# A change to a kernel

A Trainium2 kernel in raw Bass. Each change is traced through the code before it is run; then its result is given, and at the end why.

## The inputs

From the reference program:

~~~python
D_MODEL = 1024
BATCH = 1
SEQ = 256
DEPTH = 2
N_A = DEPTH // 2
N_B = DEPTH - N_A
N_META = 16
POOL_WINDOWS = (2, 4, 8, 16)
N_POOL_GROUPS = len(POOL_WINDOWS)
POOL_GROUP_DIM = D_MODEL // N_POOL_GROUPS
MAX_WINDOW = max(POOL_WINDOWS)
N_HEADS = 8
QK_NOPE_DIM = 128
QK_ROPE_DIM = 64
V_HEAD_DIM = 128
Q_LORA_RANK = 384
KV_LORA_RANK = 256
ROPE_THETA = 10000.0
ATTN_SCALE = (QK_NOPE_DIM + QK_ROPE_DIM) ** -0.5
Q_BLOCK = 128
N_EXPERT_GROUPS = 4
EXPERTS_PER_GROUP = 8
N_EXPERTS = N_EXPERT_GROUPS * EXPERTS_PER_GROUP
TOP_K_IN_GROUP = 2
D_EXPERT = 256
MOE_GROUP_ROWS = 256
RMS_EPS = 1e-6
NEG_INF = -1e30
D_FF = 2816
NORM_EPS = 1e-6
NSA_HEADS = 8
NSA_KV_HEADS = 2
NSA_GROUP = NSA_HEADS // NSA_KV_HEADS
NSA_HEAD_DIM = 64
CMP_BLOCK = 32
CMP_STRIDE = 16
SEL_BLOCK = 64
SEL_TOPK = 16
WINDOW = 512
FORCE_SCORE = 1e4
SSD_HEADS = 16
SSD_HEAD_DIM = 64
SSD_D_INNER = SSD_HEADS * SSD_HEAD_DIM
SSD_GROUPS = 2
SSD_STATE = 128
SSD_CONV = 4
SSD_CHUNK = 128
SSD_NORM_EPS = 1e-5
def setup_inputs(seed=0):
    out = dict(first_inputs(seed))
    for name, value in second_inputs(seed + 1).items():
        if name != "x":
            out[name + "_2"] = value
    return out
def setup_inputs(seed=0):
    import zlib
    import numpy as np
    out = dict(_drawn_inputs(seed))
    spreads = {}
    factors = {'b_q_norm': 3.362,
     'router_g_bias': 3.202,
     'a_cmp_pe_k_2': 191.128,
     'a_cmp_pe_v_2': 8.0,
     'c_w1_2': 8.0,
     'c_w2_2': 8.0,
     'c_ln_b_2': 5.739,
     'c_k_k_2': 7.438}
    for name, (base, spread) in spreads.items():
        noise = np.random.default_rng([zlib.crc32(name.encode()), seed]).standard_normal(out[name].shape)
        drawn = base * np.exp(spread * noise) if base else spread * noise
        out[name] = __import__('jax').numpy.asarray(drawn.astype(out[name].dtype))
    for name, factor in factors.items():
        out[name] = (out[name] * factor).astype(out[name].dtype)
    return out
~~~

## The kernel

This version passes the check below. Parts that the changes do not touch are left out, as marked.

~~~python
import math
from contextlib import ExitStack
import numpy as np
import concourse.bass as bass
from concourse import mybir
F32 = mybir.dt.float32
ALU = mybir.AluOpType
ACT = mybir.ActivationFunctionType
AX = mybir.AxisListType.X
P = 128
D = 1024
KT = D // P
SEQ = 256
# ... lines 14 to 22 left out
ROPE = 64
# ... lines 24 to 32 left out
CAP = 32
# ... lines 34 to 37 left out
HD = 64
# ... lines 39 to 50 left out
RC = 32
N_RC = SEQ // RC
QW = D // 4
# ... lines 54 to 56 left out
GATE_LORA = 160
C_ID, C_ONE, C_CAUSAL, C_TRI, C_ROT, C_HEAD = 0, 128, 256, 384, 512, 640
# ... lines 59 to 61 left out
C_IOTA = C_RWK + 2 * RC
C_HSEL = C_IOTA + 8
# ... lines 64 to 81 left out
    inv = (np.float32(10000.0) ** (-np.arange(0, ROPE, 2, dtype=np.float32) / np.float32(ROPE))).astype(np.float32)
# ... lines 83 to 103 left out
UNIT = 2048
# ... lines 105 to 166 left out
def unit_order():
# ... lines 168 to 172 left out
    def matrix(name):
        rows, nk, n, wide = MATRICES[name]
        for j, (c, cw) in enumerate(strips(name)):
            plan.append((name, j, rows, nk * cw))
# ... lines 177 to 188 left out
    for j in range(2):
        plan.append(("cmp_w1", j, P, CMP_BLOCK * HD))
    for name in ("ab_xbc", "ab_z"):
        matrix(name)
# ... lines 193 to 202 stand in the diff
def layout(i):
    a = {"h0": np.concatenate([i["meta_tokens"], i["x"][0]], axis=0).T.reshape(KT, P, L1).transpose(1, 0, 2).reshape(-1),
         "vectors": np.concatenate([np.asarray(i[n]).reshape(-1)[RW_COLS if n in BY_RW_COLS else slice(None)].reshape(-1, P) for n, _ in VECTORS]).T.reshape(-1),
         "constants": constants().reshape(-1),
# ... lines 207 to 240 left out
    def at(self, n):
        return self.sem, self.base + n
    def one(self):
        self.given += 1
        return self.sem, 1
    def dma(self):
        self.given += 16
        return self.sem, 16
    def now(self):
        return self.sem, self.given
# ... lines 251 to 255 left out
        self.units, at = [], {}
# ... lines 257 to 270 left out
        self.slot, self.before, self.turn = [], [], []
        used, turns = [s - SLOTS for s in range(SLOTS)], [0] * (SLOTS + EXTRA)
        for u, (name, _, _, _) in enumerate(self.units):
# ... lines 274 to 282 left out
    def take(self, name, i=0):
        assert self.units[self.taken][:2] == (name, i), (self.units[self.taken], name, i)
        self.taken += 1
        return self.taken - 1
    def free(self, u, at):
        self.freed_by[u] = at
    def arrived(self, u):
        return self.loaded[self.slot[u]], 16 * self.turn[u]
    def buf(self, u):
        _, _, rows, n = self.units[u]
        if self.slot[u] < SLOTS:
            return self.W[0:rows, self.slot[u], 0:n]
        return self.extra[0:rows, self.slot[u] - SLOTS, 0:n]
# ... lines 296 to 308 left out
        self.nc, self.ins = nc, ins
        self.signals, self.spare, self.stage = {}, [], 0
        self.h = nc.alloc_sbuf_tensor("h", [P, KT, L1], F32)
        self.xn = nc.alloc_sbuf_tensor("xn", [P, KT, L1], F32)
# ... lines 313 to 317 left out
        self.ps = nc.alloc_psum_tensor("ps", [P, 8, 512], F32)
        self.small = nc.alloc_sbuf_tensor("small", [P, 8], F32)
        self.eps = nc.alloc_sbuf_tensor("eps", [P, len(EPS)], F32)
        self.dve_step, self.act_step = Signal(nc, "dve_step"), Signal(nc, "act_step")
    def sig(self, name):
        if name not in self.signals:
            self.signals[name] = self.spare.pop() if self.spare else Signal(self.nc, name)
        return self.signals[name].begin()
# ... lines 326 to 333 left out
    def con(self, at, n=P):
        return self.cst[:, at:at + n]
    def col(self, name, i=0, n=1):
        at = VEC_AT[name] + i
        return self.vec[:, at:at + n]
def link(eng, signal, instruction):
    instruction.then_inc(*signal.one())
    eng.wait_ge(*signal.now())
def rms_norm(K, src, dst, gain, eps=1e-6, add_to=None, factor=1.0):
    nc = K.nc
    n, T = src.shape[1], src.shape[2]
    grow = factor ** -2
    squared_a, squared_v = K.sig("squared"), K.sig("squared_v")
    summed, rooted, scaled, inverse = K.sig("summed"), K.sig("rooted"), K.sig("scaled"), K.sig("inverse")
    with nc.Block() as block:
        @block.tensor
        def _(pe):
            for k in range(n):
                pe.wait_ge(*(squared_a, squared_v)[k % 2].at(k // 2 + 1))
                mm = nc.tensor.matmul(K.ps[:, 0, 0:T], K.con(C_ONE), K.sq[:, k, 0:T], start=k == 0, stop=k == n - 1)
            mm.then_inc(*summed.one())
# ... lines 355 to 368 left out
        def _(dve):
            for k in range(1, n, 2):
                nc.vector.tensor_tensor(K.sq[:, k, 0:T], src[:, k], src[:, k], ALU.mult).then_inc(*squared_v.one())
            dve.wait_ge(*rooted.at(1))
            link(dve, K.dve_step, nc.vector.reciprocal(K.rs[:, 1, 0:T], K.rs[:, 0, 0:T]))
            dve.wait_ge(*scaled.at(1))
            last = nc.vector.tensor_tensor(dst, dst, K.rs[:, 1:2, 0:T].to_broadcast([P, n, T]), ALU.mult)
            if add_to is not None:
                link(dve, K.dve_step, last)
                nc.vector.tensor_tensor(add_to, add_to, dst, ALU.add)
class Linear:
    def __init__(self, name, x, store, T=None, tiles=None, by="vector", after=None, onto=None, ready=None):
        self.ready = ready
        self.name, self.x, self.store, self.T, self.token_tiles, self.by, self.after, self.onto = name, x, store, T, tiles, by, after, onto
# ... lines 383 to 391 left out
        self.K, self.group = K, group
        self.loads = [(g, b) for g in group for b in range(len(g.loads))]
    def run(self, before={}, banks=8):
        K, nc, S = self.K, self.K.nc, self.K.stream
        made = K.sig("lin_made")
# ... lines 397 to 411 left out
            def _(sp):
                S.advance(sp)
# ... lines 414 to 452 left out
            def _(dve):
                before.get("vector", lambda dve: None)(dve)
                take(dve, "vector")
            @block.scalar
            def _(act):
                before.get("scalar", lambda act: None)(act)
                take(act, "scalar")
def load_all(K):
    nc, I = K.nc, K.ins
# ... lines 462 to 464 left out
        def _(sp):
            sp.dma_start(K.h[:].rearrange("p k t -> p (k t)"), I["h0"].rearrange("(p n) -> p n", p=P)).then_inc(*given.dma())
            sp.dma_start(K.vec[:], I["vectors"].rearrange("(p n) -> p n", p=P)).then_inc(*given.dma())
            sp.dma_start(K.cst[:], I["constants"].rearrange("(p n) -> p n", p=P)).then_inc(*given.dma())
            K.stream.advance(sp)
            sp.wait_ge(*given.now())
        @block.vector
        def _(dve):
            for i, e in enumerate(EPS):
                nc.vector.memset(K.eps[:, i:i + 1], e)
def pool_mixer(K):
    nc, I = K.nc, K.ins
# ... lines 477 to 480 left out
        S = K.stream
# ... lines 482 to 484 left out
        pooled = K.sig("pooled")
        made, stored = K.sig("tile_made"), K.sig("tile_stored")
        S.free(w_unit, made.at(KT))
        S.free(c_unit, pooled.at(POOL_G))
        block = ctx.enter_context(nc.Block())
        @block.sync
        def _(sp):
            S.advance(sp)
# ... lines 493 to 515 left out
        def _(pe):
            pe.wait_ge(*S.arrived(w_unit))
            for g in range(POOL_G):
                pe.wait_ge(*pooled.at(g + 1))
                for m in range(gt):
                    for k in range(gt):
                        mm = nc.tensor.matmul(K.ps[:, g * gt + m, 0:L1], wg[:, g * gt + k, m * P:(m + 1) * P], K.sq[:, g * gt + k],
                                              start=k == 0, stop=k == gt - 1)
                    mm.then_inc(*made.one())
# ... lines 525 to 530 left out
def moe(K, layer):
    nc, S = K.nc, K.stream
    with ExitStack() as ctx:
        def sb(name, shape, dt=F32):
            return ctx.enter_context(nc.sbuf_tensor(f"{name}_{layer}", shape, dt))
# ... lines 536 to 538 left out
        S.extra = sb("w_extra", [P, EXTRA, UNIT])
# ... lines 540 to 554 left out
        block = ctx.enter_context(nc.Block())
        @block.sync
        def _(sp):
            S.advance(sp)
        @block.tensor
        def _(pe):
            routing["tensor"](pe)
            pe.wait_ge(*counted.at(1))
            with pe.If(K.fullest(pe, count) > CAP):
                over_all["tensor"](pe)
            with pe.Else():
                in_slots["tensor"](pe)
        @block.scalar
        def _(act):
            routing["scalar"](act)
            act.wait_ge(*counted.at(1))
            with act.If(K.fullest(act, count) > CAP):
                over_all["scalar"](act)
            with act.Else():
                in_slots["scalar"](act)
        @block.vector
        def _(dve):
            routing["vector"](dve)
            dve.wait_ge(*counted.at(1))
            with dve.If(K.fullest(dve, count) > CAP):
                over_all["vector"](dve)
            with dve.Else():
                in_slots["vector"](dve)
        gu_done.given += KT * TURNS
        dn_done.given += 4 * TURNS
        S.extra = None
def route(K, layer, ctx, gate, pos, count, xt, counted, placed, priced, x_taken):
    nc, S_ = K.nc, K.stream
    nr = N_GROUPS + N_EXP
    def sb(name, shape):
        return ctx.enter_context(nc.sbuf_tensor(f"{name}_{layer}", shape, F32))
# ... lines 591 to 622 left out
        def take(n):
            i, half = divmod(n, 2)
            tn = Q_TILES_1[i][1]
            act.wait_ge(*x_turned.at(n + 1))
            return nc.scalar.copy(xt[0:tn, i, half * 512:(half + 1) * 512], K.ps[0:tn, n])
# ... lines 628 to 636 left out
        def do(ins):
            link(dve, K.dve_step, ins)
        v = nc.vector
        S = lambda a, b: small[:, :, a:b]
# ... lines 641 to 664 left out
        do(v.scalar_tensor_tensor(out=S(24, 32), in0=S(40, 48), scalar=NEG, in1=S(24, 32), op0=ALU.mult, op1=ALU.add))
# ... lines 666 to 700 left out
def experts_in_slots(K, layer, ctx, gate, pos, xt, placed, x_taken, gu, dn, gu_done, dn_done):
    nc, S = K.nc, K.stream
    ET = D_EXP // P
    def sb(name, shape):
        return ctx.enter_context(nc.sbuf_tensor(f"{name}_{layer}", shape, F32))
    sel, gated = sb("sel", [P, 2, 3, P]), sb("sel_gated", [P, 2, 3, P])
    xg = sb("xg", [P, 2, KT, P])
    spread = sb("spread", [P, 2, L1])
# ... lines 709 to 715 left out
    y_taken, back, added = s("y_out"), s("back"), s("added")
# ... lines 717 to 853 left out
    nc, S = K.nc, K.stream
# ... lines 855 to 860 left out
    sg = lambda name: Signal(nc, f"all_{name}_{layer}")
    turned, copied, gate_spread = sg("turned"), sg("copied"), sg("gate_spread")
# ... lines 863 to 937 left out
        def _(sp):
            sp.dma_start(out, K.h[:, :, 0:SEQ]).then_inc(*saved.dma())
            sp.wait_ge(*saved.now())
# ... lines 941 to 952 left out
    nc, S = K.nc, K.stream
# ... lines 954 to 974 left out
        hk_made, hq_made, sq_made, summed, rooted = K.sig("hk_made"), K.sig("hq_made"), K.sig("squared"), K.sig("summed"), K.sig("rooted")
# ... lines 976 to 979 left out
        s_made, s_ready, e_made, p_ready = K.sig("s_made"), K.sig("s_ready"), K.sig("e_made"), K.sig("p_ready")
        t_made, t_taken, pv_made, o_taken = K.sig("t_made"), K.sig("t_taken"), K.sig("pv_made"), K.sig("o_taken")
# ... lines 982 to 994 left out
        block = ctx.enter_context(nc.Block())
        @block.sync
        def _(sp):
            S.advance(sp)
# ... lines 999 to 1255 left out
        def _(dve):
            nc.vector.tensor_copy(K.h[:, :, 0:SEQ], K.xn[:, :, N_META:])
# ... lines 1258 to 1260 left out
        self.K, self.gain, self.grow = K, gain, factor ** -2
        self.made, self.squared, self.inverse = K.sig("out_made"), K.sig("out_rooted"), K.sig("out_inverse")
        self.scaled_v, self.scaled_a, self.turned = K.sig("out_scaled_v"), K.sig("out_scaled_a"), K.sig("out_turned")
# ... lines 1264 to 1269 left out
        nc, K = self.K.nc, self.K
# ... lines 1271 to 1278 left out
        nc, K = self.K.nc, self.K
# ... lines 1280 to 1288 left out
        nc, K = self.K.nc, self.K
# ... lines 1290 to 1299 left out
    nc, S = K.nc, K.stream
# ... lines 1301 to 1306 left out
        high, low = sb("ffn_wh", [P, parts, UNIT], F32R), sb("ffn_wl", [P, parts, UNIT], F32R)
# ... lines 1308 to 1313 left out
        x_high, x_split, squared, summed = K.sig("x_high"), K.sig("x_split"), K.sig("squared"), K.sig("squares_added")
        totalled, rooted = K.sig("summed"), K.sig("rooted")
        w_high, w_split, unit_done = K.sig("w_high"), K.sig("w_split"), K.sig("unit_done")
# ... lines 1317 to 1320 left out
        last = len(FF_ORDER) - 1
# ... lines 1322 to 1324 left out
        block = ctx.enter_context(nc.Block())
        @block.sync
        def _(sp):
            S.advance(sp)
# ... lines 1329 to 1401 left out
        def _(pool):
            pool.wait_ge(*squared.at(2))
            for j, w in enumerate((4, 2, 1)):
                if j:
                    pool.wait_ge(*summed.at(j))
                nc.gpsimd.tensor_tensor(sq[:, 0:w], sq[:, 0:w], sq[:, w:2 * w], ALU.add).then_inc(*summed.one())
# ... lines 1408 to 1478 left out
def branches(K, X, qkv, tv, xbc, z, cv, rows, dta, acs, joined):
    nc, S = K.nc, K.stream
    scale = HD ** -0.5
# ... lines 1482 to 1493 left out
    with ExitStack() as ctx:
        def sb(name, shape):
            return ctx.enter_context(nc.sbuf_tensor(name, shape, F32))
# ... lines 1497 to 1518 left out
        s_made, s_ready, e_made = K.sig("s_made"), K.sig("s_ready"), K.sig("e_made")
        t_made, t_taken, pv_made, o_taken = K.sig("t_made"), K.sig("t_taken"), K.sig("pv_made"), K.sig("o_taken")
# ... lines 1521 to 1528 left out
        block = ctx.enter_context(nc.Block())
        @block.sync
        def _(sp):
            S.advance(sp)
# ... lines 1533 to 1796 left out
    nc, S = K.nc, K.stream
    with ExitStack() as ctx:
        feat = ctx.enter_context(nc.sbuf_tensor(f"feat_{K.next()}", [P, n, SEQ], F32))
        made, taken, unit_done = K.sig("tile_made"), K.sig("tile_stored"), K.sig("unit_done")
# ... lines 1801 to 1804 left out
        block = ctx.enter_context(nc.Block())
        @block.sync
        def _(sp):
            S.advance(sp)
# ... lines 1809 to 1832 left out
        def _(act):
            post.scalar(act)
        @block.vector
        def _(dve):
            for m in range(n // 2):
                dve.wait_ge(*made.at(m + 1))
                to = place(feat, m)
                nc.vector.tensor_copy(to, K.ps[:, m % 4, :].rearrange("p (j t) -> p j t", j=to.shape[1])).then_inc(*taken.one())
            post.vector(dve)
def ssd_chunks(K, cv, z, dt, dta, acs, row, normw, joined):
# ... lines 1843 to 1845 left out
    with ExitStack() as ctx:
        def sb(name, shape):
            return ctx.enter_context(nc.sbuf_tensor(name, shape, F32))
# ... lines 1849 to 1854 left out
        made, taken = K.sig("tile_made"), K.sig("tile_stored")
# ... lines 1856 to 1877 left out
            def _(act):
                nc.scalar.activation(acs[:, 0, 1], acs[:, 0, 1], ACT.Exp)
                nc.scalar.activation(acs[:, 1, 2], acs[:, 1, 0], ACT.Exp).then_inc(*e_done.one())
                nc.scalar.activation(z[:], z[:], ACT.Silu)
# ... lines 1882 to 1903 left out
        made, s_ready, e_made, ready = K.sig("s_made"), K.sig("s_ready"), K.sig("e_made"), K.sig("p_ready")
        used, y_made, y_off = K.sig("t_made"), K.sig("pv_made"), K.sig("o_taken")
        with nc.Block() as block:
            @block.sync
            def _(sp):
                K.stream.advance(sp)
# ... lines 1910 to 1934 left out
            def _(act):
                for u in range(n):
                    act.wait_ge(*s_ready.at(u + 1))
                    nc.scalar.activation(seg[:, u % 2], seg[:, u % 2], ACT.Exp).then_inc(*e_made.one())
                act.wait_ge(*used.at(1))
                for c in range(2):
                    for g in range(SSD_GROUPS):
                        last = nc.scalar.activation(xd[:, c, g * 512:(g + 1) * 512], xs[:, c, g * 512:(g + 1) * 512], ACT.Square,
                                                    accum_out=ms[:, c, g, 0:1])
                link(act, K.act_step, last)
                nc.scalar.activation(ms[:, :, :, 1:2], ms[:, :, :, 0:1], ACT.Sqrt, bias=K.eps[:, 1:2], scale=1.0 / (HG * HD)).then_inc(*used.one())
            @block.vector
            def _(dve):
# ... lines 1948 to 1950 left out
                for u in range(n + 1):
# ... lines 1952 to 1960 left out
                    if u >= 1:
                        c, g, q = units[u - 1]
                        dve.wait_ge(*e_made.at(u))
                        v.tensor_tensor(seg[:, (u - 1) % 2], seg[:, (u - 1) % 2], cb[:, c, g:g + 1].to_broadcast([P, 4, P]), ALU.mult).then_inc(*ready.one())
                dve.wait_ge(*y_made.at(n))
                dve.wait_ge(*y_off.at(1))
                for c in range(2):
                    do(v.tensor_tensor(hp(xs[:, c]), hp(xs[:, c]), wide(row[:, 2]).to_broadcast([P, 16, HD]), ALU.mult))
                    for g in range(SSD_GROUPS):
                        part = xs[:, c, g * 512:(g + 1) * 512]
                        do(v.tensor_tensor(part, part, K.ps[:, 2 + 2 * c + g], ALU.add))
                        if c == 1:
                            tmp = xdd[:, g * 512:(g + 1) * 512]
# ... lines 1974 to 1978 left out
                do(v.reciprocal(ms[:, :, :, 0:1], ms[:, :, :, 1:2]))
                for c in range(2):
                    for g in range(SSD_GROUPS):
# ... lines 1982 to 1988 stand in the diff
    with ExitStack() as ctx:
        def sb(name, shape):
            return ctx.enter_context(nc.sbuf_tensor(name, shape, F32))
        v, g = sb("rw_v", [P, N_RC, QW]), sb("rw_g", [P, N_RC, QW])
        r = sb("rw_r", [P, KT, SEQ])
        y = by_chunk(flat(r))
        with ExitStack() as inner:
            def sbi(name, shape):
                return inner.enter_context(nc.sbuf_tensor(name, shape, F32))
            k, sg, a = (sbi(f"rw_{n}", [P, KT, SEQ]) for n in ("k", "sg", "a"))
            kp = sbi("rw_kp", [P, N_RC, QW])
            low = sbi("rw_low", [P, 2, SEQ])
            mix_v = flat(kp).rearrange("p (k t) -> p k t", t=SEQ)
            rwkv_projections(K, gain, r, k, sg, a, mix_v, low)
            ar = sbi("rw_ar", [P, KT, 2, SEQ])
# ... lines 2004 to 2020 stand in the diff
                for a in range(2):
                    mm = nc.tensor.transpose(at[:, a, s], y[:, 2 * m + s, a * P:(a + 1) * P], K.con(C_ID))
            return mm
        project_joined(K, turn, lambda feat, m: feat[:, :, 2 * RC * m:2 * RC * (m + 1)], KT, "c_w_o", post_gain)
def rwkv_projections(K, gain, r, k, sg, a, mix_v, low):
    nc = K.nc
    X = K.xn[:, :, 0:SEQ]
    with ExitStack() as ctx:
        def sb(name, shape):
            return ctx.enter_context(nc.sbuf_tensor(name, shape, F32))
# ... lines 2031 to 2036 left out
        def matrix(name, x, store, **more):
            return Linear(f"c_{name}", x, store, **more)
# ... lines 2039 to 2052 left out
        def vector(dve):
            nc.vector.tensor_tensor(xx[:, :, 1:], X[:, :, 0:SEQ - 1], X[:, :, 1:], ALU.subtract)
            link(dve, K.dve_step, nc.vector.tensor_scalar(xx[:, :, 0:1], X[:, :, 0:1], -1.0, None, ALU.mult))
            for i in MIX_ORDER:
                for kt in range(KT):
                    last = nc.vector.scalar_tensor_tensor(out=mix[i][:, kt], in0=xx[:, kt], scalar=K.col("c_mu_2", 8 * i + kt),
# ... lines 2059 to 2171 stand in the diff
                v_.tensor_tensor(ch(kk[:])[:, f], ch(k[:])[:, f], end, ALU.mult)
def rwkv_scores(K, bt, kt, rk, kend, ar, bp, kp, sc, bon):
    nc = K.nc
    bend = K.xn[:, :, 0:SEQ]
    turned, taken_v, taken_a = K.sig("t_made"), K.sig("taken_v"), K.sig("taken_a")
    made, masked = K.sig("tile_made"), K.sig("tile_stored")
    quad = lambda q: slice(q * RC, (q + 1) * RC)
    with nc.Block() as block:
        @block.tensor
        def _(pe):
            for n in range(8):
                src = (bend, kend)[n // 4]
                for s in range(2):
                    c = 2 * (n % 4) + s
                    for a in range(2):
                        at = s * QW + a * P
                        for q in range(4):
                            mm = nc.tensor.matmul(K.ps[quad(q), n, at:at + P], src[:, 4 * a + q, c * RC:(c + 1) * RC], K.con(C_ID), start=True, stop=True,
                                                  tile_position=(0, q * RC))
# ... lines 2191 to 2206 left out
            for c in range(N_RC):
                for f in range(KT):
                    at = c * 4 + f // 4 * 2
                    mm = nc.tensor.matmul(K.ps[quad(f % 4), 0, at:at + 2], rk[:, f, c * RC:(c + 1) * RC], K.con(C_HSEL, 2), start=True, stop=True,
                                          tile_position=(0, f % 4 * RC))
            mm.then_inc(*made.one())
        @block.scalar
        def _(act):
            for n in range(1, 8, 2):
                act.wait_ge(*turned.at(n + 1))
                nc.scalar.copy((bp, kp)[n // 4][:, 2 * (n % 4):2 * (n % 4) + 2], K.ps[:, n].rearrange("p (s n) -> p s n", s=2)).then_inc(*taken_a.one())
        @block.vector
        def _(dve):
            v = nc.vector
            for n in range(0, 8, 2):
                dve.wait_ge(*turned.at(n + 1))
                v.tensor_copy((bp, kp)[n // 4][:, 2 * (n % 4):2 * (n % 4) + 2], K.ps[:, n].rearrange("p (s n) -> p s n", s=2)).then_inc(*taken_v.one())
            for b in range(4):
                dve.wait_ge(*made.at(b + 1))
                for par in range(2):
                    of_u = K.ps[:, 4 * par + b].rearrange("p (u w j t) -> p u w j t", u=4, w=2, j=2)
                    to_u = sc[:, 8 * b:8 * b + 8].rearrange("p (u r) (w j) t -> p u r w j t", r=2, j=2)[:, :, par]
                    for j in range(2):
                        mask = K.con(C_RWK + j * RC, RC).rearrange("p (a b t) -> p a b t", a=1, b=1).to_broadcast([P, 4, 2, RC])
                        last = v.tensor_tensor(to_u[:, :, :, j], of_u[:, :, :, j], mask, ALU.mult)
# ... lines 2232 to 2261 stand in the diff
                for b in range(4):
                    if j:
                        pe.wait_ge(*taken.at(b + 1))
                    for c in (2 * b, 2 * b + 1):
                        for g in range(4):
                            at = c % 2 * QW + g * HD
                            for q in range(4):
                                R = slice(q * RC, (q + 1) * RC)
                                mm = nc.tensor.matmul(K.ps[R, b, at:at + HD], sc[R, 4 * c + g, 2 + j], v[R, c, g * HD:(g + 1) * HD], start=True, stop=True)
                    mm.then_inc(*made.one())
                for c in range(4 * j, 4 + 3 * j):
                    if j:
                        pe.wait_ge(*kv_taken.at(4))
                    for g in range(4):
                        a, par = divmod(g, 2)
                        at = c % 4 * P + a * HD
                        for q in range(4):
                            R = slice(q * RC, (q + 1) * RC)
# ... lines 2280 to 2283 left out
        def _(act):
            for j in range(2):
                for b in range(4):
                    act.wait_ge(*made.at(4 * j + b + 1))
                    nc.scalar.copy(nv[j][:, 2 * b:2 * b + 2], K.ps[:, b].rearrange("p (s n) -> p s n", s=2)).then_inc(*taken.one())
                for c in range(4 * j, 4 + 3 * j):
                    act.wait_ge(*kv_made.at(4 + 3 * j))
                    of_q = K.ps[:, 4:8, c % 4 * P:(c % 4 + 1) * P].rearrange("p q (a i) -> p q a i", a=2)
                    nc.scalar.copy(kv[c].rearrange("p (a q) i -> p q a i", q=4), of_q).then_inc(*kv_taken.one())
        @block.vector
        def _(dve):
# ... lines 2295 to 2309 stand in the diff
        S, Sd = (room2[:, j * KT * HD:(j + 1) * KT * HD].rearrange("p (f i) -> p f i", i=HD) for j in range(2))
        W, SA = room[:, 0:QW], room[:, QW:2 * QW]
        as_made, w_ready, sa_made, sa_ready = K.sig("s_made"), K.sig("s_ready"), K.sig("e_made"), K.sig("p_ready")
        sa_ready_a, rs_made = K.sig("sa_ready_a"), K.sig("rs_made")
        st_made, st_ready, y_made = K.sig("t_made"), K.sig("t_taken"), K.sig("pv_made")
        quad = lambda q: slice(q * RC, (q + 1) * RC)
# ... lines 2316 to 2320 left out
        block = ctx.enter_context(nc.Block())
        @block.tensor
        def _(pe):
            def read_state(c, j):
                tok = slice(c * RC, (c + 1) * RC)
# ... lines 2326 to 2358 left out
        def _(act):
            for c in range(N_RC):
                act.wait_ge(*sa_made.at(2 * c + 2))
                nc.scalar.copy(SA[:, P:2 * P], K.ps[:, 3, 0:P]).then_inc(*sa_ready_a.one())
        @block.vector
        def _(dve):
            vv = nc.vector
            for c in range(N_RC):
                if c:
                    dve.wait_ge(*as_made.at(c))
                    vv.tensor_tensor(of_g(W), of_par[:, :, :, 0], of_g(nv[0][:, c]), ALU.add).then_inc(*w_ready.one())
                    if c < N_RC - 1:
                        link(dve, K.dve_step, vv.tensor_tensor(Sd[:], S[:], cl[:, :, c:c + 1].to_broadcast([P, KT, HD]), ALU.mult))
                        vv.tensor_tensor(Sd[:], Sd[:], kv[c], ALU.add).then_inc(*K.dve_step.one())
# ... lines 2373 to 2375 left out
                if c:
                    dve.wait_ge(*rs_made.at(c))
                    vv.tensor_tensor(of_g(y[:, c]), of_par[:, :, :, 1], of_g(nv[1][:, c]), ALU.add).then_inc(*K.dve_step.one())
                    read = K.dve_step.now()
                if c < N_RC - 1:
# ... lines 2381 to 2383 left out
                    vv.tensor_tensor(by_aq(S), state, by_aq(Sd if c else kv[0]), ALU.add).then_inc(*st_ready.one())
                dve.wait_ge(*y_made.at(c + 1))
                if c:
# ... lines 2387 to 2393 stand in the diff
        def sb(name, shape):
# ... lines 2395 to 2401 stand in the diff
        heads = lambda ap: ap.rearrange("p (h d) -> p h d", d=HD)
        Y = heads(y.rearrange("p c n -> p (c n)"))
        V = heads(v[:].rearrange("p c n -> p (c n)"))
        TMP = heads(tmp)
        wide = lambda i: st[:, i].to_broadcast([P, n, HD])
# ... lines 2407 to 2414 stand in the diff
            nc.scalar.activation(st[:, 2], st[:, 1], ACT.Sqrt, bias=K.eps[:, 2:3], scale=1.0 / HD).then_inc(*sq_done.one())
        @block.vector
        def _(dve):
# ... lines 2418 to 2421 left out
            vv.tensor_tensor(Y, Y, wide(0), ALU.subtract).then_inc(*sq_in.one())
# ... lines 2423 to 2427 left out
            dve.wait_ge(*S.arrived(unit))
# ... lines 2429 to 2431 left out
                if j == 0:
                    do(last)
            last.then_inc(*scaled.one())
# ... lines 2435 to 2455 stand in the diff
    pool_mixer(K)
    rms_norm(K, K.h[:], K.xn[:], K.col("ffn_norm", 0, KT))
    moe(K, 0)
# ... lines 2459 to 2470 left out
def kernel(**inputs):
    import concourse.bacc as bacc
    from concourse.bass_utils import run_bass_kernel_spmd
    nc = bacc.Bacc("TRN2", target_bir_lowering=False, num_devices=1)
# ... lines 2475 to 2481 stand in the diff
~~~

## The check

Each version is built for the chip and then run in the instruction-level simulator with its race detector on. The run must end, and the outputs must be finite and agree with the reference within bounds. A version can fail by a data race, a semaphore race, a deadlock, NaN or inf, wrong values, a read of memory that it has not written, or a refusal by the build. The simulator fills memory that was never written with NaN and refuses most reads of bytes that still belong to an earlier tile.

## Change 1, to the kernel above

~~~diff
--- before.py
+++ after.py
@@ -193,10 +193,12 @@
     plan.extend(("ab_out", j, P, UNIT) for j in range(6))
     feed_forward("ffn2_0")
     feed_forward("ffn1_1")
-    for name in ("c_w_r", "c_w1", "c_a1", "c_g1", "c_w2", "c_a2", "c_w_k", "c_g2a", "c_g2b"):
+    for name in ("c_w_r", "c_w1", "c_a1", "c_g1", "c_w2", "c_a2", "c_w_k"):
         matrix(name)
     plan.extend(("c_w_v", j, P, UNIT) for j in range(4))
     plan.append(("ln_rows", 0, P, 2 * QW))
+    for name in ("c_g2a", "c_g2b"):
+        matrix(name)
     plan.extend(("c_w_o", j, P, UNIT) for j in range(4))
     feed_forward("ffn2_1")
     return plan
@@ -1982,7 +1984,7 @@
                         at = g * 512
                         last = v.scalar_tensor_tensor(out=joined[:, c, 512 + at:1024 + at], in0=xs[:, c, at:at + 512], scalar=ms[:, c, g, 0:1],
                                                in1=normw[:, at:at + 512], op0=ALU.mult, op1=ALU.mult)
-def rwkv(K, scratch, gain, post_gain):
+def rwkv(K, gain, post_gain):
     nc = K.nc
     flat = lambda buf: buf[:].rearrange("p f t -> p (f t)")
     by_chunk = lambda ap: ap.rearrange("p (c n) -> p c n", c=N_RC)
@@ -2004,17 +2006,17 @@
             kk = sbi("rw_kk", [P, KT, SEQ])
             cl = sbi("rw_cl", [P, KT, N_RC])
             bon = sbi("rw_bonus", [P, N_RC, 4])
-            rwkv_factors(K, low, mix_v, v, g, r, k, sg, a, kk, ar, cl)
+            rwkv_factors(K, mix_v, v, r, k, sg, a, kk, ar, cl)
             bp = sbi("rw_bp", [P, N_RC, QW])
             sc = sbi("rw_sc", [P, 32, 4, RC])
             rwkv_scores(K, a, k, r, kk, ar, bp, kp, sc, bon)
-            tm = flat(kk)[:, RC * RC:2 * RC * RC].rearrange("p (u t) -> p u t", t=RC)
+            tm = flat(kk)[:, RC * RC:2 * RC * RC].rearrange("p (t u) -> p u t", t=RC)
             nv = [by_chunk(flat(b)[:, 0:2 * D]) for b in (K.xn, K.sq)]
             kv = [(flat(k) if c < 4 else flat(a))[:, c % 4 * 512 + c // 4 * 512:(c % 4 + 1) * 512 + c // 4 * 512] for c in range(N_RC - 1)]
             kv = [x.rearrange("p (f i) -> p f i", i=HD) for x in kv]
-            rwkv_inverse(K, sc, v, kp, kv, tm, nv, scratch, flat(sg), flat(kk))
+            rwkv_inverse(K, sc, v, kp, kv, flat(kk)[:, RC * RC:2 * RC * RC], nv, flat(sg), flat(kk))
             rwkv_chunks(K, ar, cl, bp, kv, sc, tm, nv, y, flat(a), flat(sg))
-            rwkv_output(K, y, v, g, bon, flat(K.xn)[:, 0:2 * D])
+            rwkv_output(K, y, v, low, g, bon, flat(K.xn)[:, 0:2 * D])
         def turn(m):
             at = K.ps[:, m % 4].rearrange("p (a q s t) -> p a s q t", a=2, q=4, s=2)
             for s in range(2):
@@ -2059,113 +2061,114 @@
                                                           in1=X[:, kt], op0=ALU.mult, op1=ALU.add)
                 last.then_inc(*mix_made.one())
         project.run(before={"vector": vector})
-def rwkv_factors(K, low, mix_v, v, g, r, k, sg, a, kk, ar, cl):
+def rwkv_factors(K, mix_v, v, r, k, sg, a, kk, ar, cl):
     nc, S = K.nc, K.stream
     c1, c2 = K.sq[:, :, 0:SEQ], K.xn[:, :, 0:SEQ]
     ch = lambda ap: ap.rearrange("p f (c t) -> p f c t", t=RC)
-    squared, made, rooted = K.sig("squared"), K.sig("tile_made"), K.sig("rooted")
-    kk_in, cum, cum2, cexp = K.sig("s_ready"), K.sig("exp_asked"), K.sig("pooled"), K.sig("exp_done")
-    g_made, g_taken, v_made, v_unit = K.sig("lin_made"), K.sig("lin_stored_s"), K.sig("t_made"), K.sig("unit_done")
-    ga, gb = S.take("c_g2a"), S.take("c_g2b")
-    wv = [S.take("c_w_v", j) for j in range(4)]
-    S.free(ga, g_made.at(4))
-    S.free(gb, g_made.at(4))
-    for j in range(4):
-        S.free(wv[j], v_unit.at(j + 1) if j < 3 else v_made.at(N_RC))
-    tok = lambda c: slice(c * RC, (c + 1) * RC)
-    quad = lambda q, c: K.ps[q * RC:(q + 1) * RC, c // 2, c % 2 * QW:(c % 2 + 1) * QW]
-    with nc.Block() as block:
+    rate = -math.exp(-0.5)
+    with ExitStack() as ctx:
+        inv = ctx.enter_context(nc.sbuf_tensor("rw_inv", [P, 2, 2 * KT], F32))
+        kk_in, squared, summed, rooted = K.sig("s_ready"), K.sig("squared"), K.sig("summed"), K.sig("rooted")
+        inv_in, spread, cum, cexp = K.sig("inv_in"), K.sig("tile_made"), K.sig("exp_asked"), K.sig("exp_done")
+        v_made, v_taken, v_unit = K.sig("lin_made"), K.sig("lin_stored_s"), K.sig("unit_done")
+        wv = [S.take("c_w_v", j) for j in range(4)]
+        for j in range(4):
+            S.free(wv[j], v_unit.at(j + 1))
+        tok = lambda c: slice(c * RC, (c + 1) * RC)
+        block = ctx.enter_context(nc.Block())
         @block.sync
         def _(sp):
             S.advance(sp)
         @block.tensor
         def _(pe):
-            pe.wait_ge(*S.arrived(ga))
-            pe.wait_ge(*S.arrived(gb))
-            for c in range(N_RC):
-                for q in range(4):
-                    nc.tensor.matmul(quad(q, c), low[:, 0, tok(c)], S.buf(ga)[:, q * QW:(q + 1) * QW], start=True, stop=False, tile_position=(0, q * RC))
-                for q in range(4):
-                    mm = nc.tensor.matmul(quad(q, c), low[0:GATE_LORA - P, 1, tok(c)], S.buf(gb)[:, q * QW:(q + 1) * QW], start=False, stop=True,
-                                          tile_position=(0, q * RC))
-                if c % 2:
-                    mm.then_inc(*g_made.one())
+            def values(chunks):
+                for j in range(4):
+                    pe.wait_ge(*S.arrived(wv[j]))
+                    for i in range(2):
+                        kt = 2 * j + i
+                        for c in chunks:
+                            if kt == 0 and c >= 4:
+                                pe.wait_ge(*v_taken.at(c - 3))
+                            for q in range(4):
+                                at = i * D + q * QW
+                                mm = nc.tensor.matmul(K.ps[q * RC:(q + 1) * RC, 4 + c % 4, 0:QW], mix_v[:, kt, tok(c)], S.buf(wv[j])[:, at:at + QW],
+                                                      start=kt == 0, stop=kt == KT - 1, tile_position=(0, q * RC))
+                            if kt == KT - 1 and c < 4:
+                                mm.then_inc(*v_made.one())
+                    if chunks[0] == 4:
+                        mm.then_inc(*v_unit.one())
+            values((0, 1))
             pe.wait_ge(*squared.at(1))
+            for t in range(2):
+                for f in range(KT):
+                    mm = nc.tensor.matmul(K.ps[:, 0, 2 * KT * t + 2 * f:2 * KT * t + 2 * f + 2], ar[:, f, 0, t * P:(t + 1) * P], K.con(C_HSEL, 2),
+                                          start=True, stop=True)
+            mm.then_inc(*summed.one())
+            values((2, 3))
+            pe.wait_ge(*inv_in.at(1))
             for f in range(KT):
-                mm = nc.tensor.matmul(K.ps[:, 4 + f // 2, (f % 2) * SEQ:(f % 2 + 1) * SEQ], K.con(C_HEAD), ar[:, f, 0], start=True, stop=True)
-            mm.then_inc(*made.one())
-            for j in range(4):
-                pe.wait_ge(*S.arrived(wv[j]))
-                for i in range(2):
-                    kt = 2 * j + i
-                    for c in range(N_RC):
-                        if kt == 0 and c < 4:
-                            pe.wait_ge(*g_taken.at(c + 1))
-                        if kt == 0 and c == 4:
-                            pe.wait_ge(*rooted.at(1))
-                        for q in range(4):
-                            at = i * D + q * QW
-                            mm = nc.tensor.matmul(K.ps[q * RC:(q + 1) * RC, c, 0:QW], mix_v[:, kt, tok(c)], S.buf(wv[j])[:, at:at + QW],
-                                                  start=kt == 0, stop=kt == KT - 1, tile_position=(0, q * RC))
-                        if kt == KT - 1:
-                            mm.then_inc(*v_made.one())
-                if j < 3:
-                    mm.then_inc(*v_unit.one())
+                for t in range(2):
+                    mm = nc.tensor.matmul(K.ps[:, f // 2, f % 2 * SEQ + t * P:f % 2 * SEQ + (t + 1) * P], ar[:, f, 0, t * P:(t + 1) * P], K.con(C_ID),
+                                          start=True, stop=True)
+            mm.then_inc(*spread.one())
+            values((4, 5, 6, 7))
         @block.scalar
         def _(act):
+            def take(c):
+                return nc.scalar.copy(v[:, c], K.ps[:, 4 + c % 4, 0:QW])
+            for f in range(KT):
+                last = nc.scalar.activation(kk[:, f], k[:, f], ACT.Copy, scale=K.col("c_k_k_2", f))
+            last.then_inc(*kk_in.one())
             act.wait_ge(*kk_in.at(1))
             nc.scalar.activation(ar[:, :, 0], kk[:], ACT.Square).then_inc(*squared.one())
-            for b in range(4):
-                act.wait_ge(*g_made.at(b + 1))
-                nc.scalar.copy(g[:, 2 * b:2 * b + 2], K.ps[:, b].rearrange("p (c n) -> p c n", c=2)).then_inc(*g_taken.one())
-            act.wait_ge(*made.at(1))
-            nc.scalar.activation(ar[:, :, 1], K.ps[:, 4:8].rearrange("p b (f t) -> p (b f) t", f=2), ACT.Sqrt).then_inc(*rooted.one())
             act.wait_ge(*cum.at(1))
-            nc.scalar.activation(c2, c1, ACT.Exp).then_inc(*cexp.one())
-            nc.scalar.activation(sg[:], sg[:], ACT.Exp).then_inc(*cexp.one())
-            link(act, K.act_step, nc.scalar.activation(c1, c1, ACT.Exp, scale=-1.0))
+            nc.scalar.activation(c2, c1, ACT.Exp, scale=rate).then_inc(*cexp.one())
+            link(act, K.act_step, nc.scalar.activation(c1, c1, ACT.Exp, scale=-rate))
             nc.scalar.copy(cl[:], ch(c2)[:, :, :, RC - 1]).then_inc(*cexp.one())
-            for c in range(N_RC):
+            act.wait_ge(*summed.at(1))
+            nc.scalar.activation(inv[:], K.ps[:, 0, 0:4 * KT].rearrange("p (t h) -> p t h", t=2), ACT.Sqrt).then_inc(*rooted.one())
+            for c in range(4):
                 act.wait_ge(*v_made.at(c + 1))
-                nc.scalar.copy(v[:, c], K.ps[:, c, 0:QW])
+                take(c).then_inc(*v_taken.one())
+            act.wait_ge(*v_unit.at(4))
+            for c in range(4, N_RC):
+                take(c)
         @block.vector
         def _(dve):
             v_ = nc.vector
             do = lambda ins: link(dve, K.dve_step, ins)
+            keep = ar[:, 0, 1]
+            do(v_.memset(keep, 1.0))
+            do(v_.memset(ch(ar[:, :, 1])[:, 0, :, 0:1], 0.0))
             for f in range(KT):
-                last = v_.tensor_scalar(kk[:, f], k[:, f], K.col("c_k_k_2", f), None, ALU.mult)
-            last.then_inc(*kk_in.one())
+                last = v_.tensor_tensor_scan(c1[:, f], keep, sg[:, f], 0.0, ALU.mult, ALU.add)
+            last.then_inc(*cum.one())
+            dve.wait_ge(*cum.at(1))
             for f in range(KT):
-                last = v_.tensor_scalar(c2[:, f], a[:, f], 1.0, K.col("c_k_a_2", f), ALU.subtract, ALU.mult)
+                last = v_.tensor_scalar(ar[:, f, 1], a[:, f], 1.0, K.col("c_k_a_2", f), ALU.subtract, ALU.mult)
             do(last)
-            do(v_.scalar_tensor_tensor(out=k[:], in0=c2, scalar=1.0, in1=k[:], op0=ALU.add, op1=ALU.mult))
-            do(v_.tensor_scalar(sg[:], sg[:], -math.exp(-0.5), None, ALU.mult))
-            src, dst = sg[:], c1
-            s = 1
-            while s < RC:
-                v_.tensor_copy(ch(dst)[:, :, :, 0:s], ch(src)[:, :, :, 0:s])
-                for f in range(KT):
-                    last = v_.tensor_tensor(ch(dst)[:, f, :, s:], ch(src)[:, f, :, s:], ch(src)[:, f, :, 0:RC - s], ALU.add)
-                do(last)
-                src, dst = dst, (c2 if dst is c1 else c1)
-                s *= 2
-            assert src is c1
-            v_.tensor_tensor(sg[:], c1, sg[:], ALU.subtract).then_inc(*cum.one())
-            dve.wait_ge(*rooted.at(1))
-            do(v_.tensor_scalar(ar[:, :, 1], ar[:, :, 1], 1e-12, None, ALU.max))
-            do(v_.reciprocal(ar[:, :, 1], ar[:, :, 1]))
-            do(v_.tensor_tensor(kk[:], kk[:], ar[:, :, 1], ALU.mult))
-            do(v_.tensor_tensor(a[:], a[:], kk[:], ALU.mult))
+            dve.wait_ge(*kk_in.at(1))
+            do(v_.scalar_tensor_tensor(out=k[:], in0=ar[:, :, 1], scalar=1.0, in1=k[:], op0=ALU.add, op1=ALU.mult))
             dve.wait_ge(*cexp.at(1))
             do(v_.tensor_tensor(ar[:, :, 1], c2, r[:], ALU.mult))
             for f in range(KT):
                 last = v_.scalar_tensor_tensor(out=r[:, f], in0=r[:, f], scalar=K.col("c_r_k_2", f), in1=k[:, f], op0=ALU.mult, op1=ALU.mult)
             do(last)
             dve.wait_ge(*cexp.at(2))
-            v_.scalar_tensor_tensor(out=ar[:, :, 0], in0=sg[:], scalar=-1.0, in1=kk[:], op0=ALU.mult, op1=ALU.mult).then_inc(*K.dve_step.one())
-            dve.wait_ge(*cexp.at(3))
-            v_.tensor_tensor(a[:], a[:], c1, ALU.mult).then_inc(*K.dve_step.one())
             do(v_.tensor_tensor(k[:], k[:], c1, ALU.mult))
+            dve.wait_ge(*rooted.at(1))
+            do(v_.tensor_scalar(inv[:], inv[:], 1e-12, None, ALU.max))
+            do(v_.reciprocal(inv[:], inv[:]))
+            for t in range(2):
+                each = inv[:, t].rearrange("p (f h a) -> p f h a", h=2, a=1).to_broadcast([P, KT, 2, HD])
+                last = v_.tensor_copy(ar[:, :, 0, t * P:(t + 1) * P].rearrange("p f (h d) -> p f h d", h=2), each)
+            last.then_inc(*inv_in.one())
+            dve.wait_ge(*spread.at(1))
+            do(v_.tensor_tensor(kk[:], kk[:], K.ps[:, 0:4].rearrange("p b (f t) -> p (b f) t", f=2), ALU.mult))
+            do(v_.tensor_tensor(a[:], a[:], kk[:], ALU.mult))
+            do(v_.scalar_tensor_tensor(out=ar[:, :, 0, 1:], in0=c2[:, :, 0:SEQ - 1], scalar=-1.0, in1=kk[:, :, 1:], op0=ALU.mult, op1=ALU.mult))
+            do(v_.tensor_scalar(ch(ar[:, :, 0])[:, :, :, 0:1], ch(kk[:])[:, :, :, 0:1], -1.0, None, ALU.mult))
+            do(v_.tensor_tensor(a[:], a[:], c1, ALU.mult))
             for f in range(KT):
                 end = cl[:, f].rearrange("p (c a) -> p c a", a=1).to_broadcast([P, N_RC, RC])
                 v_.tensor_tensor(ch(c2)[:, f], ch(a[:])[:, f], end, ALU.mult)
@@ -2232,30 +2235,15 @@
                 last.then_inc(*masked.one())
             dve.wait_ge(*made.at(5))
             v.tensor_copy(bon[:], K.ps[:, 0, 0:4 * N_RC].rearrange("p (c h) -> p c h", c=N_RC))
-def rwkv_inverse(K, sc, v, kp, kv, tm, nv, scratch, room, room2):
+def rwkv_inverse(K, sc, v, kp, kv, turned, nv, room, room2):
     nc = K.nc
     with ExitStack() as ctx:
         square = lambda ap: ap.rearrange("p (s t) -> p s t", s=RC)
         N, T = square(room[:, 0:RC * RC]), square(room[:, RC * RC:2 * RC * RC])
         prod = square(room2[:, 0:RC * RC])
-        out, back = K.sig("inv_out"), K.sig("inv_back")
-        solved, made, taken = K.sig("p_ready"), K.sig("tile_made"), K.sig("tile_stored")
+        made, taken = K.sig("tile_made"), K.sig("tile_stored")
         kv_made, kv_taken = K.sig("kv_made"), K.sig("kv_taken")
         block = ctx.enter_context(nc.Block())
-        @block.sync
-        def _(sp):
-            for q in range(4):
-                dst = scratch[0, q * 32:(q + 1) * 32].rearrange("u (s t) -> s u t", s=RC)
-                sp.dma_start(dst, sc[q * RC:(q + 1) * RC, :, 0]).then_inc(*out.dma())
-            sp.wait_ge(*out.now())
-            sp.dma_start(N[:].rearrange("p s t -> p (s t)"), scratch[0]).then_inc(*back.dma())
-            sp.wait_ge(*solved.at(1))
-            sp.dma_start(scratch[1], prod[:].rearrange("p s t -> p (s t)")).then_inc(*out.dma())
-            sp.wait_ge(*out.now())
-            for q in range(4):
-                src = scratch[1, q * 32:(q + 1) * 32].rearrange("u (s t) -> s u t", s=RC)
-                sp.dma_start(tm[q * RC:(q + 1) * RC], src).then_inc(*back.dma())
-            sp.wait_ge(*back.now())
         @block.tensor
         def _(pe):
             for j in range(2):
@@ -2295,15 +2283,15 @@
             vv = nc.vector
             do = lambda ins: link(dve, K.dve_step, ins)
             do(vv.memset(T[:], 0.0))
-            do(vv.memset(T[:].rearrange("p s t -> p (s t)")[:, 0:RC * RC:RC + 1], 1.0))
-            dve.wait_ge(*back.at(16))
+            vv.memset(T[:].rearrange("p s t -> p (s t)")[:, 0:RC * RC:RC + 1], 1.0)
+            do(vv.transpose(N[:], sc[:, :, 0].rearrange("p u t -> p t u")))
             for t in range(RC - 1):
                 n, m = RC - 1 - t, t + 1
                 pr = prod[:].rearrange("p s t -> p (s t)")[:, 0:n * m].rearrange("p (n m) -> p n m", m=m)
-                coef = N[:, t, t + 1:].rearrange("p (n a) -> p n a", a=1).to_broadcast([P, n, m])
+                coef = N[:, t + 1:, t:t + 1].to_broadcast([P, n, m])
                 do(vv.tensor_tensor(pr, coef, T[:, t:t + 1, 0:m].to_broadcast([P, n, m]), ALU.mult))
                 do(vv.tensor_tensor(T[:, t + 1:, 0:m], T[:, t + 1:, 0:m], pr, ALU.add))
-            vv.tensor_copy(prod[:], T[:].rearrange("p t s -> p s t")).then_inc(*solved.one())
+            vv.transpose(square(turned), T[:])
 def rwkv_chunks(K, ar, cl, bp, kv, sc, tm, nv, y, room, room2):
     nc = K.nc
     with ExitStack() as ctx:
@@ -2387,7 +2375,7 @@
                     dve.wait_ge(*read)
                 half = K.ps[:, 2:4, P:2 * P]
                 vv.tensor_tensor(y[:, c].rearrange("p (a n) -> p a n", a=2), half, (y if c else nv[1])[:, c].rearrange("p (a n) -> p a n", a=2), ALU.add)
-def rwkv_output(K, y, v, g, bon, tmp):
+def rwkv_output(K, y, v, low, g, bon, tmp):
     nc, S = K.nc, K.stream
     n = 4 * N_RC
     with ExitStack() as ctx:
@@ -2395,7 +2383,11 @@
             return ctx.enter_context(nc.sbuf_tensor(name, shape, F32))
         st = sb("rw_st", [P, 4, n, 1])
         sq_in, sq_done, scaled = K.sig("exp_asked"), K.sig("exp_done"), K.sig("gated")
+        g_made, g_taken = K.sig("lin_made"), K.sig("lin_stored_s")
         unit = S.take("ln_rows")
+        ga, gb = S.take("c_g2a"), S.take("c_g2b")
+        S.free(ga, g_made.at(4))
+        S.free(gb, g_made.at(4))
         ln = S.buf(unit).rearrange("p (j n) -> p j n", j=2)
         S.free(unit, scaled.at(1))
         block = ctx.enter_context(nc.Block())
@@ -2407,8 +2399,28 @@
         @block.sync
         def _(sp):
             S.advance(sp)
+        @block.tensor
+        def _(pe):
+            pe.wait_ge(*S.arrived(ga))
+            pe.wait_ge(*S.arrived(gb))
+            for c in range(N_RC):
+                tok = slice(c * RC, (c + 1) * RC)
+                for q in range(4):
+                    R = slice(q * RC, (q + 1) * RC)
+                    nc.tensor.matmul(K.ps[R, c, 0:QW], low[:, 0, tok], S.buf(ga)[:, q * QW:(q + 1) * QW], start=True, stop=False, tile_position=(0, q * RC))
+            for c in range(N_RC):
+                tok = slice(c * RC, (c + 1) * RC)
+                for q in range(4):
+                    R = slice(q * RC, (q + 1) * RC)
+                    mm = nc.tensor.matmul(K.ps[R, c, 0:QW], low[0:GATE_LORA - P, 1, tok], S.buf(gb)[:, q * QW:(q + 1) * QW], start=False, stop=True,
+                                          tile_position=(0, q * RC))
+                if c % 2:
+                    mm.then_inc(*g_made.one())
         @block.scalar
         def _(act):
+            for b in range(4):
+                act.wait_ge(*g_made.at(b + 1))
+                nc.scalar.copy(g[:, 2 * b:2 * b + 2], K.ps[:, 2 * b:2 * b + 2, 0:QW]).then_inc(*g_taken.one())
             act.wait_ge(*sq_in.at(1))
             nc.scalar.activation(TMP, Y, ACT.Square).then_inc(*sq_done.one())
             act.wait_ge(*sq_in.at(2))
@@ -2435,21 +2447,22 @@
             do(vv.tensor_tensor(TMP, V, bon[:].rearrange("p c (h a) -> p (c h) a", a=1).to_broadcast([P, n, HD]), ALU.mult))
             dve.wait_ge(*scaled.at(1))
             do(vv.tensor_tensor(Y, Y, TMP, ALU.add))
+            dve.wait_ge(*g_taken.at(4))
             vv.tensor_tensor(y, y, g[:], ALU.mult)
-def second_block(K, scratch):
+def second_block(K):
     for layer in range(2):
         gain = lambda j: K.col("norm_gains_2", (6 * layer + j) * KT, KT)
         ffn(K, f"ffn1_{layer}", gain(0), gain(1))
         if layer == 0:
             nsa_ssd(K, gain(2), gain(3))
         else:
-            rwkv(K, scratch, gain(2), gain(3))
+            rwkv(K, gain(2), gain(3))
         ffn(K, f"ffn2_{layer}", gain(4), gain(5))
-def token_model_kernel(nc, ins, out, scratch):
+def token_model_kernel(nc, ins, out):
     K = Core(nc, ins)
     load_all(K)
     first_block(K)
-    second_block(K, scratch)
+    second_block(K)
     store_tokens(K, out)
 def first_block(K):
     rms_norm(K, K.h[:], K.xn[:], K.col("a_norm", 0, KT))
@@ -2475,7 +2488,6 @@
     arrays = {f"in_{n}": a for n, a in layout({n: np.asarray(inputs[n]) for n in INS}).items()}
     ins = {n[3:]: nc.dram_tensor(n, a.shape, F32, kind="ExternalInput").ap() for n, a in arrays.items()}
     out = nc.dram_tensor("out", (P, KT, SEQ), F32, kind="ExternalOutput").ap()
-    scratch = nc.dram_tensor("scratch", (2, P, RC * RC), F32, kind="Internal").ap()
-    token_model_kernel(nc, ins, out, scratch)
+    token_model_kernel(nc, ins, out)
     result = run_bass_kernel_spmd(nc, [arrays], core_ids=[0])
     return np.ascontiguousarray(np.asarray(result.results[0]["out"]).transpose(2, 1, 0)).reshape(1, SEQ, D)
~~~

### Trace

1. Hunks in order.
 - Plan: `c_g2a`, `c_g2b` move behind `c_w_v` and `ln_rows`.
 - `rwkv`: scratch dropped, `tm` view becomes `"p (t u) -> p u t"`, `low` goes to `rwkv_output`.
 - `rwkv_factors`: new `rw_inv` [P,2,16]; banks 0-3 for norms, 4-7 for values; signals `summed`, `inv_in`, `spread`, `v_taken`; scan for the cumulative sum.
 - `rwkv_inverse`: DRAM round trip replaced by two `vv.transpose` calls.
 - `rwkv_output`: gate matmuls into banks 0-7, signals `g_made`, `g_taken`.
 - Entry points: `scratch` removed.

2. Does take order match the plan? `take` asserts it. After `c_w_k` come `c_w_v` 0..3 in factors, then `take("ln_rows")`, `take("c_g2a")`, `take("c_g2b")`, then `c_w_o`. The plan lists the same. Closed.

3. Can the stream starve? `values((0, 1))` runs j=0..3 before any `v_unit` increment, so all four `wv` units must be resident together (8 KiB per partition each). The value of SLOTS is in lines left out. In output, `ln_rows`, `ga` and `gb` follow units already freed by the end of factors if there are at least three slots. No cycle shows in the printed lines; the slot count is a residual risk.

4. Value counts. `v_made` rises at kt=7 for c=0,1, then for c=2,3: total 4. The third call raises `v_unit` on the c=7, q=3 matmul of kt=1,3,5,7: total 4, matching `v_unit.at(j + 1)`. No matmul carries two increments, because `c < 4` and `chunks[0] == 4` exclude each other. At kt=0, c=4 waits `v_taken.at(1)` and c=7 waits `v_taken.at(4)`; ACT gives four. ACT takes 4..7 after `v_unit.at(4)`, the last matmul. The Trainium skill's TensorE page says matmuls complete in program order, so this covers all of them.

5. PSUM. Chunks 0..3 open groups in banks 4..7, one per bank and quadrant, with `start` only at kt=0. The `summed` matmuls touch bank 0, columns 16t+2f to 31. Can their zero regions break the value groups? The Trainium skill's PSUM page limits clearing to the bank and quadrants written, so no. Spread writes banks 0-3 after `inv_in`, which follows `rooted`, the end of ACT's read of bank 0. DVE reads banks 0-3 while PE writes and ACT reads only 4-7. No collision.

6. Deadlock across engines in factors. ACT gives `kk_in` and `squared` freely, then waits `cum`. DVE gives `cum` without outside waits. ACT gives `cexp` 1 and 2, then needs `summed`, which needs `squared` and values(0,1). DVE goes `kk_in`, `cexp` 1, 2, `rooted`, `inv_in`. PE gives `v_made` 3 and 4 before waiting `inv_in`; ACT then gives `v_taken` 1..4. Acyclic.

7. Scan. `keep = ar[:, 0, 1]` is set to 1.0, then `ch(ar[:, :, 1])[:, 0, :, 0:1]` to 0.0 at tokens 0, 32, ..., 224, each under `do`. State becomes keep*state+sg: restart at each chunk. All operands are [P,256] starting at partition 0. The next writer of that row follows `dve.wait_ge(*cum.at(1))`. The old factor -exp(-0.5) on `sg` is now `scale=rate` inside Exp: c2 = exp(rate*cum), c1 = exp(-rate*cum). Same values.

8. In-place hazards. DVE rewrites `k` after `kk_in.at(1)`, so ACT's read of `k` is over. `kk` reads `k` before the `(a-1)*k_a+1` factor, as in the old code. ACT's in-place Exp on `c1` stands under `link` and the `cl` copy follows it, so `cexp` 2 covers both c1 and cl. `ar[:, :, 0]` squares are overwritten by the broadcast copies after `rooted`, which implies the `summed` matmuls have read them.

9. Norm layout. Out = lhsT.T @ rhs gives [128 tokens, 2] per f and t, stored as `inv[token, t, 2f+h]`. The copy puts it at feature f*128+h*64+d. The identity matmul returns [feature, token] in bank f//2 at column f%2*256+t*128, exactly what `"p b (f t) -> p (b f) t"` reads. Sqrt, max 1e-12 and reciprocal match the old order.

10. Exclusive decay. Old: exp(cum - sg). New: `c2[:, :, 0:SEQ - 1]` against `kk[:, :, 1:]`. At token 33, c2[32] is right. At token 32, c2[31] is wrong (should be 1), but the following `do` writes -kk at every chunk start. Token 0, skipped by the first instruction, is written there too. `c2` is overwritten only afterwards, and ACT's read for `cl` ended by `cexp` 2. The removed exponential of `sg` has no reader left: `flat(sg)` is only room.

11. Copy with `scale=K.col(...)`: the Trainium skill's ScalarE page allows a [128,1] pointer scale. Whether the builder treats Copy specially is not stated.

12. Inverse. Old: N[q*32+u, s, t] = sc[q*32+s, u, 0, t]. New input view is [s, t, u]; block t is 32x32 over (s, u) and turns into N[q*32+u, t, s]. The coefficient `N[:, t + 1:, t:t + 1]` is then system element (s=t, t'>t): the old `N[:, t, t + 1:]`. At t=0, n=31, m=1; at t=15, n=16, m=16; at t=30, n=1, m=31. Shapes agree.

13. Return. T[q*32+u, t, s] transposed per t gives turned[q*32+s, t, u]. The new `tm` view [p, u, t] reads turned[p, t, u] = T[q*32+u, t, s]. Old `tm` held the same. The final transpose follows `do`, and its target, kk words 1024..2047, is disjoint from `prod` at 0..1023. The Trainium skill's VectorE page gives independent 32x32 blocks and SBUF output, which fits. It does not say whether the builder takes three-dimensional, strided fp32 operands here. `tm`'s readers are in lines left out; a stride of 32 elements is an ordinary element step.

14. Initialisation. The diagonal memset has no link, but `do(vv.transpose(...))` behind it on the strict FIFO does, and N is disjoint from T. `sc` was masked in the previous block. With the `sync` block went `back`, `solved` and `out`; `dve.wait_ge(*back.at(16))` went too, so nothing waits on a lost increment.

15. Output gate. `low` and the call both sit inside `inner`, so `low` is still alive. Each (c, q) opens one group at bank c; the second pass closes it with `start=False`, no other start hitting that bank and quadrant. `g_made` rises at c=1,3,5,7. ACT at b=0 reads banks 0,1 while PE writes 2 onward. `g_taken` reaches 4, and DVE waits `g_taken.at(4)` before `y*g`. ACT now waits for gate weights before Square, but those loads depend on no Square result. `low[0:32, 1]` pairs with 32 rows of `gb`, as before.

16. Space: `rw_inv` adds 128 bytes and is closed before `bp` and `sc` are allocated. Small.

17. No fault was found. The riskiest new access is the pair of block transposes replacing DRAM; their index maps close through `coef = N[:, t + 1:, t:t + 1]` and the `"p (t u) -> p u t"` view. Remaining doubt is operand acceptance for `transpose` and the unseen slot count. The forecast is a pass.

Verdict before the run: it passes the check (chance of passing: 83 in 100).

### Result

The version passed the check. It also gave the right result on a Trainium2 chip.

## Why change 1 passed

A near version failed with a data race:

~~~text
RaceCondition: Single-core race (core 0)
WRITE(rw_k) without proper synchronization with prior op READ(rw_k) which is DVE instruction #1538, but this WRITE is only synchronized with DVE instructions through #1537.
Prior Instruction I-20994 : DVE TensorScalarPtr wait:S[dve_step]>=294 out=[dt.float32@rw_r_set:[[2048, 128], [1, 256]]] in=[dt.float32@rw_r_set:[[2048, 128], [1, 256]], dt.float32@vec_set+232:[[305, 128], [1, 1]], dt.float32@rw_k_set:[[2048, 128], [1, 256]]] op0=AluOpType.mult reverse0=False op1=AluOpType.mult reverse1=False apply_transpose=False is_tensor_scalar_addr=False is_scalar_tensor_tensor=True is_tensor_tensor_scan=False negate_second_output=False 
[cut]
~~~

From that version to this one:

~~~diff
--- before.py
+++ after.py
@@ -2154,4 +2154,5 @@
             for f in range(KT):
                 last = v_.scalar_tensor_tensor(out=r[:, f], in0=r[:, f], scalar=K.col("c_r_k_2", f), in1=k[:, f], op0=ALU.mult, op1=ALU.mult)
+            do(last)
             dve.wait_ge(*cexp.at(2))
             do(v_.tensor_tensor(k[:], k[:], c1, ALU.mult))
~~~

The place most easily broken is the rewrite of `k` in `rwkv_factors`. The loop `for f in range(KT):` reads `k[:, f]` into `r[:, f]`. The next DVE write of `k` is `do(v_.tensor_tensor(k[:], k[:], c1, ALU.mult))`. Between them stand `do(last)` and `dve.wait_ge(*cexp.at(2))`. Only the first waits for the DVE reads: `link` puts an increment of `dve_step` on the last of the eight instructions and waits for it. `cexp.at(2)` is raised by ACT after its `cl` copy and says nothing about those reads.

The near version lacked `do(last)`. Its message names a WRITE of `rw_k` against a READ by a `TensorScalarPtr` whose scalar comes from `vec` and whose output is `rw_r`. That is the `c_r_k_2` loop. The write was synchronized with DVE only through #1537, one short of the reader #1538.

The deciding rule comes from the message: this DVE write of all of `k`, after DVE reads of its slices, needs a wait that covers the readers. It is not shown for every same-engine pair: in the version that passed, ACT reads `c1` into `c2` and then rewrites `c1` with no wait between the two. The Trainium skill's VectorE page measures only the same-engine read after write as stale, so harm from this order on a chip is not run.

The rest holds too. The transposes keep the old index maps, chunk starts of `ar[:, :, 0]` are overwritten with the negated `kk`, and `g_taken.at(4)` guards the gate product.

The trace in hindsight. The forecast was right. Steps 4 to 10, 12, 13 and 15 decided it: signal counts, bank split, decay shift, transpose maps and gate waits agree with the code when recounted. Step 8 is incomplete: it covers ACT's read of `k` before the first rewrite, but never asks what orders the `c_r_k_2` loop's reads before the multiply by `c1`; `do(last)` does. The pass settles the doubts left open in steps 11 and 13, a pointer scale on Copy and strided fp32 operands of `transpose`, and step 3's residual doubt about the slots. Step 3 rested on the left-out value of SLOTS, and step 13 on left-out readers of `tm`.

To carry over. When vector work is reordered so that an in-place rewrite follows a loop that reads the same buffer, check for a wait on that loop's own last instruction. A wait on another engine's signal between the two does not cover the loop's reads unless that engine had itself waited for them before it signalled.
